# A change to a kernel

A Trainium2 kernel in raw Bass. Each change is traced through the code before it is run; then its result is given, and at the end why.

## The inputs

From the reference program:

~~~python
D_MODEL = 1024
BATCH = 1
SEQ = 512
DEPTH = 1
DEC_BATCH = 8
DEC_SEQ = 4
PAST_LEN = 4096
PAGE_SIZE = 128
MIX_WIDTH = D_MODEL
POOL_WIDTH = MIX_WIDTH // 2
POOL_WINDOWS = (2, 4, 8, 16)
POOL_GROUPS = len(POOL_WINDOWS)
POOL_GROUP_DIM = POOL_WIDTH // POOL_GROUPS
POOL_BUF = max(POOL_WINDOWS) - 1
SGU_WIDTH = MIX_WIDTH - POOL_WIDTH
SGU_HEADS = 4
SGU_HEAD_DIM = SGU_WIDTH // SGU_HEADS
CHUNK = 128
IN_WIDTH = POOL_WIDTH + 2 * SGU_WIDTH
N_EXPERTS = 32
TOP_K = 4
D_FF = D_MODEL
SWIGLU_LIMIT = 7.0
SWIGLU_ALPHA = 1.702
MOE_BLOCK = 128
PLE_DIM = 256
RMS_EPS = 1e-6
LN_EPS = 1e-5
kernel_name = "hybrid_pool_sgu_moe_decoder_step"
_drawn_inputs = setup_inputs
def setup_inputs(seed: int = 0) -> dict:
    key = jax.random.key(seed)
    ks = jax.random.split(key, 32)
    f32 = jnp.float32
    nrm = lambda k, shape, scale: jax.random.normal(k, shape, f32) * scale
    return {
        "x_prompt": nrm(ks[0], (BATCH, SEQ, D_MODEL), 1.0),
        "x_sample": nrm(ks[1], (DEC_BATCH, DEC_SEQ, D_MODEL), 1.0),
        "state_pool": nrm(ks[2], (DEPTH, DEC_BATCH, POOL_BUF, POOL_WIDTH), 1.0),
        "p_prompt": nrm(ks[3], (DEPTH, BATCH, SEQ, PLE_DIM), 1.0),
        "p_sample": nrm(ks[4], (DEPTH, DEC_BATCH, DEC_SEQ, PLE_DIM), 1.0),
        "norm_mix": 1.0 + nrm(ks[5], (DEPTH, D_MODEL), 0.01),
        "w_in": nrm(ks[6], (DEPTH, D_MODEL, IN_WIDTH), D_MODEL ** -0.5),
        "w_pool": nrm(ks[7], (DEPTH, POOL_GROUPS, POOL_GROUP_DIM, POOL_GROUP_DIM), POOL_GROUP_DIM ** -0.5),
        "pool_scale": 1.0 + nrm(ks[8], (DEPTH, POOL_GROUPS, POOL_GROUP_DIM), 0.1),
        "sgu_ln_g": 1.0 + nrm(ks[9], (DEPTH, SGU_HEADS, SGU_HEAD_DIM), 0.01),
        "sgu_ln_b": nrm(ks[10], (DEPTH, SGU_HEADS, SGU_HEAD_DIM), 0.01),
        "sgu_w": nrm(ks[11], (DEPTH, SGU_HEADS, CHUNK, CHUNK), CHUNK ** -0.5),
        "sgu_b": 1.0 + nrm(ks[12], (DEPTH, SGU_HEADS, CHUNK), 0.1),
        "w_out": nrm(ks[13], (DEPTH, MIX_WIDTH, D_MODEL), MIX_WIDTH ** -0.5),
        "norm_ffn": 1.0 + nrm(ks[14], (DEPTH, D_MODEL), 0.01),
        "w_router": nrm(ks[15], (DEPTH, D_MODEL, N_EXPERTS), D_MODEL ** -0.5),
        "b_router": nrm(ks[16], (DEPTH, N_EXPERTS), 0.01),
        "w_up": nrm(ks[17], (DEPTH, N_EXPERTS, D_MODEL, 2 * D_FF), D_MODEL ** -0.5),
        "b_up": nrm(ks[18], (DEPTH, N_EXPERTS, 2 * D_FF), 0.01),
        "w_down": nrm(ks[19], (DEPTH, N_EXPERTS, D_FF, D_MODEL), D_FF ** -0.5),
        "b_down": nrm(ks[20], (DEPTH, N_EXPERTS, D_MODEL), 0.01),
        "w_ple_gate": nrm(ks[21], (DEPTH, D_MODEL, D_MODEL), D_MODEL ** -0.5),
        "w_ple_proj": nrm(ks[22], (DEPTH, PLE_DIM, D_MODEL), PLE_DIM ** -0.5),
        "norm_final": 1.0 + nrm(ks[23], (D_MODEL,), 0.01),
    }
def setup_inputs(seed=0):
    import zlib
    import numpy as np
    out = dict(_drawn_inputs(seed))
    spreads = {}
    factors = {'sgu_ln_g': 19.588,
     'sgu_ln_b': 65.024,
     'b_up': 8.0,
     'b_down': 59.875,
     'norm_final': 194.799,
     'norm_mix': 2.748,
     'norm_ffn': 10.959,
     'b_router': 8.0}
    for name, (base, spread) in spreads.items():
        noise = np.random.default_rng([zlib.crc32(name.encode()), seed]).standard_normal(out[name].shape)
        drawn = base * np.exp(spread * noise) if base else spread * noise
        out[name] = __import__('jax').numpy.asarray(drawn.astype(out[name].dtype))
    for name, factor in factors.items():
        out[name] = (out[name] * factor).astype(out[name].dtype)
    return out
~~~

## The kernel

This version passes the check below. Parts that the changes do not touch are left out, as marked.

~~~python
# ... lines 1 to 3 stand in the diff
F32 = mybir.dt.float32
F32R = mybir.dt.float32r
I32 = mybir.dt.int32
U32 = mybir.dt.uint32
ALU = mybir.AluOpType
ACT = mybir.ActivationFunctionType
AX = mybir.AxisListType
P = 128
RING = 6
SPLIT = 3
UP_CHUNKS = 8
# ... lines 15 to 18 left out
def build(nc, x_prompt, x_sample, state_pool, p_prompt, p_sample, norm_mix, w_in, w_pool, pool_scale,
# ... lines 20 to 22 left out
    SEQ, D = x_prompt.shape[1:]
    DB, DS = x_sample.shape[:2]
    NS = DB * DS
    T = SEQ + NS
    TT = SEQ // P + 1
    LAST = TT - 1
# ... lines 29 to 31 left out
    G = PW // P
# ... lines 33 to 37 left out
    E = w_router.shape[2]
    FF = w_down.shape[2]
# ... lines 40 to 42 left out
    OVER = T * TOPK // P - 1
    NBLK = E + OVER + 2
    LEAD = 16
    SB = LEAD + DS
# ... lines 47 to 52 stand in the diff
    dn_dram = w_down.rearrange("a e (c j p) n -> (a e c) p j n", p=P, j=2)
    ctx = ExitStack()
    with ctx:
        def sb(name, shape, dt=F32, scope=ctx):
            return scope.enter_context(nc.sbuf_tensor(name, shape, dt))
        def sem(name):
            return ctx.enter_context(nc.semaphore(name))
# ... lines 60 to 71 left out
        block_iota = sb("block_iota", [P, NBLK])
# ... lines 73 to 94 stand in the diff
        gates = sb("gates", [P, TT, 4, E])
        with ExitStack() as s:
# ... lines 97 to 135 left out
        with ExitStack() as s:
# ... lines 137 to 144 left out
            with ExitStack() as s2:
# ... lines 146 to 148 left out
                junk = sb("junk", [P, D], scope=s2)
            mix_lo = sb("mix_lo", [P, KD - 1, T], F32R, scope=s)
            xn2 = sb("xn2", [P, D], scope=s)
# ... lines 152 to 158 stand in the diff
                sumB = sb("sumB", [P, EXT], scope=s2)
                diff = sb("diff", [P, T], scope=s2)
                gated = sb("gated", [P, T], scope=s2)
# ... lines 162 to 207 left out
            before = sb("before", [P, P], scope=s)
# ... lines 209 to 216 left out
            expert_iota = sb("expert_iota", [P, E], scope=s)
# ... lines 218 to 226 left out
        with ExitStack() as s:
            w_hi = sb("w_hi", [P, SPLIT, 2 * FF], F32R, scope=s)
            w_lo = sb("w_lo", [P, SPLIT, 2 * FF], F32R, scope=s)
            lin = sb("lin", [P, FF], scope=s)
# ... lines 231 to 235 left out
            glu = sb("glu", [P, FF], scope=s)
            route_tmp = sb("route_tmp", [P, TT, TOPK, E], scope=s)
# ... lines 238 to 245 stand in the diff
            sb("unused_rows", [P, 2, D], scope=s)
# ... lines 247 to 252 left out
            sb("bias_picks", [P, 2, P], scope=s)
# ... lines 254 to 260 left out
        HT = T // 2
# ... lines 262 to 266 left out
        ps = ctx.enter_context(nc.psum_tensor("ps", [P, 8, 512], F32))
# ... lines 268 to 283 left out
        def banks(name):
            n = 2 * (JOB[name] % 4)
            return ps[:, n:n + 2, :]
        h2_banks = ps[:, 4:6, :]
        logits_bank = ps[:, 6, :]
# ... lines 289 to 295 stand in the diff
        def w_out_part(k):
# ... lines 297 to 313 left out
        ld = {n: sem("ld_" + n) for n in (
# ... lines 315 to 317 left out
        s_const = sem("constants_made")
# ... lines 319 to 335 left out
        s_top = sem("tops")
# ... lines 337 to 344 stand in the diff
        s_hi = sem("chunk_hi")
# ... lines 346 to 366 left out
        s_pTp = sem("p_transposed")
# ... lines 368 to 375 stand in the diff
        s_picks = sem("picks_ready")
# ... lines 377 to 383 left out
        s_plep = sem("embedding_done")
        s_ple = sem("embedding_copied")
        s_code = sem("row_codes_ready")
        s_stage = sem("columns_staged")
        s_gather = sem("x_rows_landed")
# ... lines 389 to 395 stand in the diff
        s_act = sem("activation_ready")
# ... lines 397 to 399 left out
        s_y = sem("y_rows_ready")
        s_scat = sem("y_rows_stored")
        s_xzero = sem("x_rows_zeroed")
# ... lines 403 to 429 left out
        gu = ps[:, 0:4, :].rearrange("p a b -> p (a b)")
        dn = ps[:, 4:6, :].rearrange("p a b -> p (a b)")
        tp = ps[:, 6:8, :].rearrange("p a b -> p (a b)")
        def wait_lo(eng, J, s):
            eng.wait_ge(s_lo, STEP_CHUNKS * J + s + 1)
# ... lines 435 to 441 stand in the diff
        def wait_hi(eng, J, s):
            eng.wait_ge(s_hi, STEP_CHUNKS * J + s + 1)
        def wait_split_used(eng, used, J, s):
            if not (isinstance(J, int) and STEP_CHUNKS * J + s < SPLIT):
                eng.wait_ge(used, STEP_CHUNKS * J + s - SPLIT + 1)
# ... lines 447 to 454 left out
        def _(sp):
# ... lines 456 to 507 left out
            def load_dn(J, s, e, c):
                raw_free(J, s)
# ... lines 510 to 516 stand in the diff
                    load_dn(J, 2 * UP_CHUNKS + c, e_dn, c)
            sp.wait_ge(s_mix, 2 * G)
            sp.wait_ge(s_out, 16)
            for t in range(TT):
# ... lines 521 to 523 left out
                if t == LAST:
                    sp.wait_ge(s_outa, 1)
# ... lines 526 to 531 stand in the diff
                if c == FIRST_GATHER:
                    sp.wait_ge(s_gather, 16)
# ... lines 534 to 537 left out
            n_over = sp.value_load(over_i[0:1, 0:1], min_val=0, max_val=OVER)
            with sp.If(n_over > 0):
                with sp.Fori(0, OVER) as b:
                    with sp.If(b < n_over):
                        e_up = sp.value_load(block_expert_i[0:1, bass.ds(b + E, 1)], min_val=0, max_val=E - 1)
# ... lines 543 to 576 left out
        def _(pool):
            chain = [0]
            def link(ins):
                chain[0] += 1
                ins.then_inc(s_pchain, 1)
                pool.wait_ge(s_pchain, chain[0])
# ... lines 583 to 592 left out
            pool.affine_select(out=sgu_w_sb[:], in_=sgu_w_sb[:], compare_op=ALU.is_ge, fill=0.0, base=0,
                               pattern=[[0, G], [-1, P]], channel_multiplier=1).then_inc(s_wpart, 1)
            link(pool.memset(same_seq[:], 1.0))
            link(pool.affine_select(out=same_seq[:], in_=same_seq[:], compare_op=ALU.is_ge, fill=0.0, base=0,
                                    pattern=[[-DS, DB], [0, DS]], channel_multiplier=1))
            pool.affine_select(out=same_seq[:], in_=same_seq[:], compare_op=ALU.is_ge, fill=0.0, base=DS - 1,
                               pattern=[[DS, DB], [0, DS]], channel_multiplier=-1).then_inc(s_wpart, 1)
            pool.memset(ext[:, :, 0:LEAD], 0.0).then_inc(s_ext0, 1)
            pool.memset(ext[:, :, LEAD + SEQ:], 0.0).then_inc(s_ext0, 1)
            link(pool.iota(pos_iota[:], pattern=[[1, LEAD]], base=1, channel_multiplier=0,
                           allow_small_or_imprecise_dtypes=True))
# ... lines 604 to 607 left out
            pool.affine_select(out=before[:], in_=before[:], compare_op=ALU.is_gt, fill=0.0, base=0,
                               pattern=[[1, P]], channel_multiplier=-1).then_inc(s_const, 1)
            pool.iota(expert_iota[:], pattern=[[1, E]], base=0, channel_multiplier=0,
                      allow_small_or_imprecise_dtypes=True).then_inc(s_const, 1)
            pool.iota(slot_iota[:], pattern=[[1, P]], base=0, channel_multiplier=0,
                      allow_small_or_imprecise_dtypes=True).then_inc(s_const, 1)
            pool.iota(block_iota[:], pattern=[[1, NBLK]], base=0, channel_multiplier=0,
                      allow_small_or_imprecise_dtypes=True).then_inc(s_const, 1)
            link(pool.iota(row_code[:], pattern=[[TOPK * P, TT], [1, TOPK]], base=-NO_ROW, channel_multiplier=TOPK,
# ... lines 617 to 627 stand in the diff
# ... lines 628 to 630 left out
            for g in range(G):
# ... lines 632 to 637 left out
                for i in range(g + 1):
# ... lines 639 to 641 left out
                    ins = pool.tensor_tensor(dst[:, lo:EXT], src[:, lo:EXT], src[:, lo - sh:EXT - sh], ALU.add)
# ... lines 643 to 648 left out
# ... lines 649 to 658 stand in the diff
                pool.tensor_tensor(rstd2[:, t:t + 1], var2[:, t:t + 1], half_neg[:, 0:1], ALU.pow).then_inc(s_rstd, 1)
            last_token = pool.to_reg(T - 1)
            last_row = pool.to_reg(T * TOPK - 1)
            def gather(u, col):
                used = u if isinstance(u, int) else pool.to_reg(u)
                pool.wait_ge(s_xzero, 1)
                if not (isinstance(u, int) and u == 0):
                    pool.wait_ge(s_xtp, used)
                for t in range(TT):
                    pool.wait_ge(s_xrow[t], 16)
                pool.indirect_dma_start(x_rows[:], None, xn_dram[:, :], bass.IndirectOffsetOnAxis(ap=col, axis=0),
                                        bounds_check=last_token, oob_is_err=False).then_inc(s_gather, 16)
            def scatter(u):
                ready = u + 1 if isinstance(u, int) else pool.to_reg(u + 1)
                pool.wait_ge(s_y, 1)
                pool.wait_ge(s_stage, ready)
                pool.wait_ge(s_y, ready)
# ... lines 676 to 689 stand in the diff
            with pool.Fori(2, E - 1) as J:
                step(J)
            with pool.If(n_over > 0):
# ... lines 693 to 701 left out
        def _(act):
# ... lines 703 to 762 left out
            for g in range(G):
                name = ("u", g)
                if g == LASTG:
                    act.wait_ge(ld["w_out"], 16)
                    act.wait_ge(s_pout, 16 * POOL_STORES)
                    act.activation(w_out_hi0[:], w_out_a[:, 0], ACT.Copy).then_inc(s_woh, 1)
                    act.activation(w_out_hi1[:], w_out_a[:, 1], ACT.Copy).then_inc(s_woh, 1)
# ... lines 770 to 776 left out
# ... lines 777 to 786 stand in the diff
            def square2(t):
                act.wait_ge(s_outd, t + 1)
# ... lines 789 to 797 stand in the diff
                               accum_out=exp_sum[:, t:t + 1]).then_inc(s_exp, 1)
            bias_high()
            for t in range(TT):
                square2(t)
                if t < LAST:
# ... lines 803 to 805 left out
                    act.activation(h2T[:], h2_banks.rearrange("p a (b n) -> p (a b) n", n=P), ACT.Copy).then_inc(s_h2d, 1)
# ... lines 807 to 813 left out
            def hi_part(J, s):
# ... lines 815 to 818 left out
                act.activation(w_hi[:, s % SPLIT, :], raw[:, slot(s), :], ACT.Copy).then_inc(s_hi, 1)
# ... lines 820 to 824 left out
# ... lines 825 to 832 stand in the diff
            def aT_high(u):
                act.wait_ge(s_atp, u + 1)
                act.activation(aT_hi[:].rearrange("p k n -> p (k n)"), tp, ACT.Copy).then_inc(s_ahi, 1)
            def swish(u):
                act.wait_ge(s_glu, u + 1)
                act.activation(glu[:], glu[:], ACT.Gelu_apprx_sigmoid).then_inc(s_gs, 1)
            def y_out(u, chunks):
                act.wait_ge(s_lused, chunks)
                if not (isinstance(u, int) and u == 0):
                    act.wait_ge(s_scat, 16 * u)
                act.activation(y_rows[:], dn, ACT.Copy).then_inc(s_y, 1)
            def step(J, first=False):
                for x in range(STEP_CHUNKS):
# ... lines 846 to 854 stand in the diff
# ... lines 855 to 861 left out
            act.activation(gatesT[:], gates_banks.rearrange("p a n -> p (a n)")[:, 0:T], ACT.Copy).then_inc(s_gthi, 1)
            act.wait_ge(s_lused, UP_CHUNKS)
# ... lines 864 to 867 left out
            n_over = act.value_load(over_i[0:1, 0:1], min_val=0, max_val=OVER)
# ... lines 869 to 875 left out
            def gate_high(c):
                wait_landed(act, J, STEP_CHUNKS + c)
                act.activation(gate_hi[c][:].rearrange("p j n -> p (j n)"), raw[:, slot(c), :], ACT.Copy).then_inc(s_ghi, 1)
            hi_part(J, UP_CHUNKS)
            hi_part(J, UP_CHUNKS + 1)
            act.wait_ge(s_lused, J * STEP_CHUNKS + UP_CHUNKS)
            aT_high(J)
            y_out(n_over + (E - 2), J * STEP_CHUNKS + UP_CHUNKS)
            hi_part(J, UP_CHUNKS + 2)
            hi_part(J, UP_CHUNKS + 3)
# ... lines 886 to 892 stand in the diff
                               ACT.Copy).then_inc(s_ple, 1)
            gate_high(0)
            gate_high(1)
            ple_out(1)
# ... lines 897 to 905 stand in the diff
                    act.wait_ge(s_gmm, i - 1)
                n = NT[TORD[i]]
                act.activation(x2T_hi[:, i % 2, :, 0:n],
                               x2_bank(i).rearrange("p a (b n) -> p (a b) n", n=P)[:, :, 0:n], ACT.Copy).then_inc(s_x2h, 1)
# ... lines 910 to 946 left out
        def _(pe):
# ... lines 948 to 1054 left out
            for g in range(G):
# ... lines 1056 to 1060 left out
                    gating_products(g)
# ... lines 1062 to 1068 stand in the diff
                last = part == 2 and ks[-1] == KD - 1
                if first:
# ... lines 1071 to 1168 left out
            pe.wait_ge(ld["p"], 32)
            pe.wait_ge(s_outd, LAST)
            for t in range(LAST):
                for k in range(KP):
                    mm = pe.transpose(ps[:, k, t * P:(t + 1) * P], p_sb[:, t, k * P:(k + 1) * P], ident[:])
            mm.then_inc(s_pTp, 1)
            h2_transposes(LAST)
# ... lines 1176 to 1184 stand in the diff
                return mm
# ... lines 1186 to 1193 left out
            mm.then_inc(s_cntp, 1)
# ... lines 1195 to 1201 stand in the diff
                mm.then_inc(s_gTp, 1)
            def over_slots():
                pe.wait_ge(s_y, 2)
# ... lines 1205 to 1219 left out
            def a_transposes(u):
                pe.wait_ge(s_act, u + 1)
                pe.wait_ge(s_xlo, u + 2)
# ... lines 1223 to 1235 stand in the diff
            def lo_products(J, s, out, parts, last):
                wait_lo(pe, J, s)
                for k, (xh, xl, base, width) in enumerate(parts):
                    for c in range(0, width, 512):
# ... lines 1240 to 1264 stand in the diff
                hi_products(J, s, *dn_args(c), fresh=(c == 0))
            def dn_lo(J, s, c):
                lo_products(J, s, *dn_args(c), c == DN_CHUNKS - 1)
            def dn_start(u):
                pe.wait_ge(s_ahi, u + 1)
                pe.wait_ge(s_alo, u + 1)
                if not (isinstance(u, int) and u == 0):
                    pe.wait_ge(s_y, u)
# ... lines 1273 to 1279 stand in the diff
                        dn_lo(J, UP_CHUNKS - 1, DN_CHUNKS - 1)
# ... lines 1281 to 1283 left out
                        over_slots()
# ... lines 1285 to 1291 stand in the diff
                    dn_hi(J, 2 * UP_CHUNKS + c, c)
                    if c > 0:
                        dn_lo(J, 2 * UP_CHUNKS + c - 1, c - 1)
# ... lines 1295 to 1307 stand in the diff
            for c in range(UP_CHUNKS):
                up_hi(0, c, c, late_low=int(c == 0))
# ... lines 1310 to 1312 left out
                    gates_transposes()
# ... lines 1314 to 1321 stand in the diff
            pe.wait_ge(s_route, 1)
            n_over = pe.value_load(over_i[0:1, 0:1], min_val=0, max_val=OVER)
# ... lines 1324 to 1332 left out
            def b_down_sum(j):
                t = BORD[j]
                if j > 0:
# ... lines 1336 to 1346 stand in the diff
            dn_start(J)
            for c in range(DN_CHUNKS):
                dn_hi(J, UP_CHUNKS + c, c)
                if c > 0:
                    dn_lo(J, UP_CHUNKS + c - 1, c - 1)
            dn_lo(J, UP_CHUNKS + DN_CHUNKS - 1, DN_CHUNKS - 1)
            tail_embedding(2)
# ... lines 1354 to 1359 stand in the diff
            b_down_sum(4)
            def x2_transposes(i):
# ... lines 1362 to 1367 stand in the diff
                    pe.wait_ge(s_bd, TT)
# ... lines 1369 to 1372 left out
            def gate_products(i, x, rows, b, w, start=False, stop=False):
                for k in range(KD):
                    cols = slice(b * 512, (b + 1) * 512)
                    mm = pe.matmul(gate_bank(i)[0:rows, b, :], x[:, i % 2, k, 0:rows],
                                   gate_hi[k // 2][:, k % 2, cols] if w == "hi" else gate_lo[:, k, cols],
                                   start=(start and k == 0), stop=(stop and k == KD - 1), skip_group_check=True)
                return mm
            x2_transposes(0)
# ... lines 1381 to 1387 stand in the diff
            gate_products(0, x2T_hi, NS, 0, "lo", stop=True)
# ... lines 1389 to 1409 left out
        def _(dve):
            chain = [0]
            def link(ins):
                chain[0] += 1
                ins.then_inc(s_chain, 1)
                dve.wait_ge(s_chain, chain[0])
# ... lines 1416 to 1427 left out
            def x_low(t):
                dve.wait_ge(s_xh, t + 1)
                cols = slice(t * P, t * P + NT[t])
                ins = dve.tensor_tensor(xTl[:, :, cols], banks(("xT", t)).rearrange("p a (b n) -> p (a b) n", n=P)[:, :, 0:NT[t]],
# ... lines 1432 to 1541 left out
            for h in range(G):
                few = bank(name)[0:NS, h * DS:(h + 1) * DS].rearrange("p (o s) -> p o s", o=1).to_broadcast([NS, DB, DS])
                ins = dve.tensor_tensor(block_w[0:NS, h, :].rearrange("p (b s) -> p b s", b=DB), few, same_seq[0:NS], ALU.mult)
# ... lines 1545 to 1591 left out
            def ranks(t):
# ... lines 1593 to 1597 left out
                link(dve.tensor_reduce(pos[:, t, :], route_tmp[:, t], AX.X, ALU.add))
                dve.tensor_tensor(picks[:, :, t, :], slot_iota[:].rearrange("p (o n) -> p o n", o=1).to_broadcast([P, TOPK, P]),
# ... lines 1600 to 1623 stand in the diff
# ... lines 1624 to 1626 left out
                for b in range(2):
                    x = resid[0:NT[i], i, b * 512:(b + 1) * 512]
                    ins = dve.tensor_tensor(x, x, out_banks(i)[0:NT[i], b, :], ALU.add)
# ... lines 1630 to 1687 left out
            dve.tensor_copy(block_expert[:, 0:E], expert_iota[:])
            lo_part(0, 0)
# ... lines 1690 to 1696 stand in the diff
                ins.then_inc(s_chain, 1)
                dve.wait_ge(s_chain, moe["base"] + moe["n"])
            def stage_scatter(u):
                if not (isinstance(u, int) and u == 0):
                    dve.wait_ge(s_scat, 16 * u)
                return dve.tensor_copy(scatter_col[:], code_of[:, bass.ds(u, 1)])
            def stage(J):
# ... lines 1704 to 1713 stand in the diff
                                  ALU.subtract).then_inc(s_xlo, 1)
            def aT_low(u):
                dve.wait_ge(s_ahi, u + 1)
                dve.tensor_tensor(aT_lo[:].rearrange("p k n -> p (k n)"), tp, aT_hi[:].rearrange("p k n -> p (k n)").bitcast(F32),
# ... lines 1718 to 1729 stand in the diff
                if x == 2:
                    mlink(dve.tensor_reduce(over_block[:], route_tmp[:], AX.X, ALU.add))
# ... lines 1732 to 1754 left out
            def step(J, first=False, second=False, over=False):
                for x in range(STEP_CHUNKS):
# ... lines 1757 to 1767 left out
                    if x == 6:
# ... lines 1769 to 1777 stand in the diff
# ... lines 1778 to 1783 left out
                if c == 6:
# ... lines 1785 to 1814 stand in the diff
# ... lines 1815 to 1817 left out
                dve.tensor_tensor(resid[0:n, t, :], resid[0:n, t, :], pair(BD_BANK[j])[0:n].rearrange("p a n -> p (a n)"),
                                  ALU.add).then_inc(s_bd, 1)
            def gate_low(c):
                dve.wait_ge(s_ghi, c + 1)
                dve.tensor_tensor(gate_lo[:, 2 * c:2 * c + 2, :].rearrange("p j n -> p (j n)"), raw[:, slot(c), :],
                                  gate_hi[c][:].rearrange("p j n -> p (j n)").bitcast(F32), ALU.subtract).then_inc(s_glo, 1)
# ... lines 1824 to 1841 left out
            def combine(i, ks=range(TOPK)):
# ... lines 1843 to 1846 left out
                for k in ks:
                    if k % 2 == 0:
                        dve.wait_ge(s_yk[i % YB][k // 2], 16 * (i // YB + 1))
                    ins = dve.scalar_tensor_tensor(out=x, in0=yk[:, k, :], scalar=topw[0:n, t, k:k + 1], in1=x,
# ... lines 1851 to 1933 left out
~~~

## The check

Each version is built for the chip and then run in the instruction-level simulator with its race detector on. The run must end, and the outputs must be finite and agree with the reference within bounds. A version can fail by a data race, a semaphore race, a deadlock, NaN or inf, wrong values, a read of memory that it has not written, or a refusal by the build. The simulator fills memory that was never written with NaN and refuses most reads of bytes that still belong to an earlier tile.

## Change 1, to the kernel above

~~~diff
--- before.py
+++ after.py
@@ -1,3 +1,4 @@
+import math
 from contextlib import ExitStack
 import concourse.bass as bass
 from concourse import mybir
@@ -47,6 +48,7 @@
     EXT = LEAD + SEQ + DB * SB
     NORM_EPS, LN_EPS = 1e-6, 1e-5
     LIMIT, ALPHA = 7.0, 1.702
+    GLU_LIMIT = LIMIT / (1.0 + math.exp(-ALPHA * LIMIT))
     xn_dram = nc.dram_tensor("xn_rows", [T, D], F32, kind="Internal").ap()
     y4_dram = nc.dram_tensor("expert_rows", [T * TOPK, D], F32, kind="Internal").ap()
     up_dram = w_up.rearrange("a e (c p) n -> (a e c) p n", p=P)
@@ -73,22 +75,23 @@
         block_expert = sb("block_expert", [P, NBLK])
         block_expert_i = sb("block_expert_i", [P, NBLK], I32)
         over_i = sb("over_i", [P, 1], I32)
-        cur_expert = sb("cur_expert", [P, 1])
-        bias_row = sb("bias_row", [P, 1])
         half_neg = sb("half_neg", [P, 16])
         with ExitStack() as s:
             w_out_hi1 = sb("w_out_hi1", [P, D], F32R, scope=s)
+        with ExitStack() as s:
+            bias_rows = sb("bias_rows", [P, FF], scope=s)
         ple0 = sb("ple0", [P, D])
         with ExitStack() as s:
             xTh = sb("xTh", [P, KD, T], F32R, scope=s)
         with ExitStack() as s:
-            bias_hl = sb("bias_hl", [P, 2 * FF + D], F32R, scope=s)
+            up_bias = sb("up_bias", [P, 2 * FF], scope=s)
+            bias_hl = sb("bias_hl", [P, D], F32R, scope=s)
         with ExitStack() as s:
             gate_hi3 = sb("gate_hi3", [P, 2, D], F32R, scope=s)
-        sb("bias_hl_up", [P, 2 * FF])
+        sb("up_bias_kept", [P, 2 * FF])
         with ExitStack() as s:
             junk_t = sb("junk_t", [P, D], scope=s)
-        sb("bias_hl_dn", [P, D])
+        sb("bias_hl_kept", [P, D])
         with ExitStack() as s:
             ple1 = sb("ple1", [P, D], scope=s)
         x_rows = sb("x_rows", [P, D])
@@ -152,7 +155,7 @@
             h2T = sb("h2T", [P, KD, P], scope=s)
             sb("rest_of_junk", [P, 4 * D + KD // 2 * PW - (KD - 1) * T - 2 * D], scope=s)
             with ExitStack() as s2:
-                bias_raw = sb("bias_raw", [P, 2 * FF + D], scope=s2)
+                bias_raw = sb("bias_raw", [P, D], scope=s2)
             with ExitStack() as s2:
                 v_sb = sb("v_sb", [P, TT, SG], scope=s2)
                 sumA = sb("sumA", [P, EXT], scope=s2)
@@ -238,8 +241,7 @@
             over_rows = sb("over_rows", [P, TT, TOPK, OVER + 2], F32R, scope=s)
             over_hits = sb("over_hits", [P, TT, TOPK, OVER + 2], scope=s)
             assert FF >= TT * TOPK * (E + OVER + 2)
-            oh_up = sb("oh_up", [P, P], F32R, scope=s)
-            sb("unused_picks", [P, P], scope=s)
+            sb("unused_picks", [P, 2 * P], scope=s)
             over_picks_b = sb("over_picks_b", [P, 2, TT, P], F32R, scope=s)
         with ExitStack() as s:
             ple_rest = sb("ple_rest", [P, TT - 2, D], scope=s)
@@ -289,7 +291,6 @@
         rank_bank = ps[:, 7, :]
         count_cols = ps[:, 6, 2 * E:3 * E]
         slot_cols = ps[:, 2, 0:E]
-        ple_banks = ps[:, 4:6, :]
         gates_banks = ps[:, 4:6, :]
         def slot(s):
             return (s + 2) % RING
@@ -337,8 +338,12 @@
         s_exp = sem("exps")
         s_mask = sem("masks")
         s_route = sem("routing_ready")
-        s_bias_hi = sem("bias_hi")
-        s_bias = sem("bias_table")
+        s_bias_hi = sem("down_bias_hi")
+        s_bias = sem("down_bias_lo")
+        s_brow = sem("up_bias_rows_landed")
+        s_bg = sem("glu_bias_spread")
+        s_bl = sem("lin_bias_spread")
+        s_clip = sem("lin_clipped")
         s_bzero = sem("bias_table_zeroed")
         s_out = sem("outputs_stored")
         ring = [sem(f"raw_landed_{i}") for i in range(RING)]
@@ -368,8 +373,6 @@
         s_pTd = sem("pT_copied")
         s_slp = sem("slots_summed")
         s_sld = sem("slots_read")
-        s_ple0p = sem("first_embedding_done")
-        s_ple0d = sem("first_embedding_copied")
         s_gTp = sem("gates_transposed")
         s_gTd = sem("gatesT_ready")
         s_overd = sem("over_slots_read")
@@ -389,7 +392,6 @@
         s_xtp = sem("x_transposed")
         s_xhi = sem("xT_hi_ready")
         s_xlo = sem("xT_lo_ready")
-        s_oh = sem("bias_picks_ready")
         s_glu = sem("glu_ready")
         s_lin = sem("lin_ready")
         s_gs = sem("swish_ready")
@@ -435,7 +437,8 @@
         over_sum = ps[:, 4, 0:OVER + 2]
         TORD = (LAST, *range(LAST))
         BORD = (0, LAST, *range(1, LAST))
-        PLE_BANK = {1: 0, 2: 0, 3: 6, 4: 0}
+        PORD = (1, 2, 3, 0, 4)
+        PLE_BANK = {1: 0, 2: 0, 3: 6, 0: 4, 4: 0}
         BD_BANK = (2, 2, 2, 2, 6)
         def pair(n):
             return ps[:, n:n + 2, :]
@@ -510,7 +513,14 @@
                 sp.dma_start(raw[:, slot(s), :].rearrange("p (j n) -> p j n", j=2),
                              dn_dram[bass.ds(e * DN_CHUNKS + c, 1), :, :, :].rearrange(
                                  "a p j n -> p (a j) n")).then_inc(ring[s % RING], 16)
+            b_up_rows = b_up.rearrange("a e (h n) -> (a e) h n", h=2)
+            def load_bias(u, e):
+                if not (isinstance(u, int) and u == 0):
+                    sp.wait_ge(s_bl, sp.to_reg(u))
+                sp.dma_start(bias_rows[:].rearrange("(q r) n -> q r n", r=32)[0:2, 0:1, :].rearrange("q r n -> q (r n)"),
+                             b_up_rows[bass.ds(e, 1), :, :].rearrange("a h n -> (a h) n")).then_inc(s_brow, 16)
             def step(J, e_up, e_dn):
+                load_bias(J + 1, e_up)
                 for c in range(UP_CHUNKS):
                     load_up(J, UP_CHUNKS + c, e_up, c)
                 for c in range(DN_CHUNKS):
@@ -526,6 +536,7 @@
                     load(w_proj_sb[:], w_ple_proj.rearrange("a (k p) n -> p (a k) n", p=P), "ple")
                     for c in range(4):
                         load_up(0, c, 0, c)
+                    load_bias(0, 0)
                 sp.wait_ge(s_xn, TT + t + 1)
                 sp.dma_start(xn_dram[t * P:t * P + NT[t], :], xn2[0:NT[t], :]).then_inc(s_xrow[t], 16)
             for c in range(4, UP_CHUNKS):
@@ -617,11 +628,7 @@
                            allow_small_or_imprecise_dtypes=True))
             for rest in range(NS, P, NS):
                 link(pool.memset(row_code[rest:rest + NS, LAST, :], 0.0))
-            link(pool.iota(bias_row[:], pattern=[[0, 1]], base=0, channel_multiplier=1,
-                           allow_small_or_imprecise_dtypes=True))
-            link(pool.tensor_scalar(bias_row[E:2 * E, :], bias_row[E:2 * E, :], float(E), None, ALU.subtract))
-            pool.tensor_scalar(bias_row[2 * E:P, :], bias_row[2 * E:P, :], 1000.0, None, ALU.add).then_inc(s_const, 1)
-            pool.wait_ge(s_const, 11)
+            pool.wait_ge(s_const, 10)
             for t in range(TT):
                 pool.wait_ge(s_lnv, t + 1)
                 pool.tensor_tensor(ln_rstd[0:NT[t], t, :], ln_var[0:NT[t], t, :], half_neg[0:NT[t], 0:G],
@@ -649,10 +656,8 @@
             pool.memset(x_rows[:], 0.0).then_inc(s_xzero, 1)
             pool.wait_ge(s_xzero, 1)
             pool.wait_ge(s_sum, G)
-            pool.memset(bias_hl[2 * E:P, 0:2 * FF].bitcast(F32), 0.0).then_inc(s_bzero, 1)
+            pool.memset(bias_hl[3 * E:P, :].bitcast(F32), 0.0).then_inc(s_bzero, 1)
             pool.wait_ge(s_bzero, 1)
-            pool.memset(bias_hl[3 * E:P, 2 * FF:].bitcast(F32), 0.0).then_inc(s_bzero, 1)
-            pool.wait_ge(s_bzero, 2)
             pool.wait_ge(s_sum, G)
             for t in range(TT):
                 pool.wait_ge(s_var, TT + t + 1)
@@ -676,14 +681,26 @@
                 pool.indirect_dma_start(y4_dram[:, :], bass.IndirectOffsetOnAxis(ap=scatter_col[:, 0:1], axis=0),
                                         y_rows[:], None,
                                         bounds_check=last_row, oob_is_err=False).then_inc(s_scat, 16)
+            def spread_bias(u):
+                first = isinstance(u, int) and u == 0
+                pool.wait_ge(s_brow, 16 * u + 16 if isinstance(u, int) else pool.to_reg(16 * u + 16))
+                if not first:
+                    pool.wait_ge(s_glu, u if isinstance(u, int) else pool.to_reg(u))
+                pool.partition_broadcast(up_bias[:, 0:FF], bias_rows[0:1, :]).then_inc(s_bg, 1)
+                if not first:
+                    pool.wait_ge(s_lin, u if isinstance(u, int) else pool.to_reg(u))
+                pool.partition_broadcast(up_bias[:, FF:], bias_rows[32:33, :]).then_inc(s_bl, 1)
             def step(J):
+                spread_bias(J + 1)
                 pool.wait_ge(s_stage, J if isinstance(J, int) else pool.to_reg(J))
                 gather(J + 2, gather_col[:, 0:1])
                 scatter(J - 1)
             pool.wait_ge(s_code, 1)
             gather(0, token_of[:, 0:1])
+            spread_bias(0)
             gather(1, token_of[:, 1:2])
             gather(2, token_of[:, 2:3])
+            spread_bias(1)
             step(1)
             pool.wait_ge(s_route, 1)
             n_over = pool.value_load(over_i[0:1, 0:1], min_val=0, max_val=OVER)
@@ -777,10 +794,8 @@
             act.activation(w_out_hi23[:], w_out_a[:, 2:4], ACT.Copy).then_inc(s_woh, 1)
             act.wait_ge(s_mix, 2 * G)
             act.wait_ge(s_out, 16)
-            for i in range(2):
-                act.dma_start(bias_raw[i * E:(i + 1) * E, 0:2 * FF], b_up[0]).then_inc(ld["bias"], 16)
             for i in range(3):
-                act.dma_start(bias_raw[i * E:(i + 1) * E, 2 * FF:], b_down[0]).then_inc(ld["bias"], 16)
+                act.dma_start(bias_raw[i * E:(i + 1) * E, :], b_down[0]).then_inc(ld["bias"], 16)
             for i in range(2):
                 act.wait_ge(ld[("w_out2", "w_out3")[i]], 16)
                 act.activation(w_out_hi_b[:, 2 * i:2 * i + 2], w_out_b[:, 2 * i:2 * i + 2], ACT.Copy).then_inc(s_woh, 1)
@@ -789,9 +804,8 @@
                 act.wait_ge(s_sq, TT + t)
                 act.activation(junk2[:], resid[:, t, :], ACT.Square, accum_out=sq2[:, t:t + 1]).then_inc(s_sq, 1)
             def bias_high():
-                act.wait_ge(ld["bias"], 80)
-                act.activation(bias_hl[0:2 * E, 0:2 * FF], bias_raw[0:2 * E, 0:2 * FF], ACT.Copy)
-                act.activation(bias_hl[0:3 * E, 2 * FF:], bias_raw[0:3 * E, 2 * FF:], ACT.Copy).then_inc(s_bias_hi, 1)
+                act.wait_ge(ld["bias"], 48)
+                act.activation(bias_hl[0:3 * E, :], bias_raw[0:3 * E, :], ACT.Copy).then_inc(s_bias_hi, 1)
             def exponentials(t):
                 act.wait_ge(s_top, t + 1)
                 act.activation(exps[:, t, :], top8[:, t, 0:TOPK], ACT.Exp, bias=neg_max[:, t:t + 1],
@@ -825,8 +839,6 @@
             hi_part(0, 0)
             hi_part(0, 1)
             hi_part(0, 2)
-            act.wait_ge(s_ple0p, 1)
-            act.activation(ple0[:, 512:], ple_banks[:, 1, :], ACT.Copy).then_inc(s_ple0d, 1)
             def xT_high(u):
                 act.wait_ge(s_xtp, u + 1)
                 act.activation(xT_hi[:].rearrange("p k n -> p (k n)"), tp, ACT.Copy).then_inc(s_xhi, 1)
@@ -846,9 +858,6 @@
                     hi_part(J, UP_CHUNKS + x)
                     if x == 0 and first:
                         swish(0)
-                    if x == 1 and first:
-                        act.wait_ge(s_ple0p, 2)
-                        act.activation(ple0[:, 0:512], ple_banks[:, 0, :], ACT.Copy).then_inc(s_ple0d, 1)
                     if x == 2 and not first:
                         y_out(J - 1, STEP_CHUNKS * J + UP_CHUNKS)
                     if x == 4:
@@ -886,7 +895,7 @@
             act.wait_ge(s_act, n_over + E)
             act.wait_ge(s_xlo, n_over + (E + 1))
             def ple_out(t):
-                act.wait_ge(s_plep, t)
+                act.wait_ge(s_plep, PORD.index(t) + 1)
                 if t == 1:
                     act.wait_ge(s_gather, 16 * n_over + 16 * (E + 1))
                 act.activation(ple[t][0:NT[t]], pair(PLE_BANK[t])[0:NT[t]].rearrange("p a n -> p (a n)"),
@@ -897,9 +906,8 @@
             gate_high(2)
             y_out(J, J * STEP_CHUNKS + STEP_CHUNKS)
             gate_high(3)
-            ple_out(2)
-            ple_out(3)
-            ple_out(4)
+            for t in PORD[1:]:
+                ple_out(t)
             def x2_high(i):
                 act.wait_ge(s_x2tp, i + 1)
                 if i >= 2:
@@ -1062,7 +1070,7 @@
                 if g == LASTG - 1:
                     gating_products(LASTG)
             pe.wait_ge(ld["router"], 32)
-            pe.wait_ge(s_const, 11)
+            pe.wait_ge(s_const, 10)
             def out_part(i, ks, part):
                 n = NT[i]
                 first = part == 0 and ks[0] == 0
@@ -1176,9 +1184,9 @@
             for k in range(KP):
                 mm = pe.transpose(ps[:, 3, k * NS:(k + 1) * NS], p_sb[0:NS, LAST, k * P:(k + 1) * P], ident[0:NS, 0:NS])
             mm.then_inc(s_pTp, 1)
-            def embedding(out, t, bs=(0, 1)):
+            def embedding(out, t):
                 pe.wait_ge(ld["ple"], 16)
-                for b in bs:
+                for b in range(2):
                     for k in range(KP):
                         mm = pe.matmul(out[0:NT[t], b, :], pT[:, k, t * P:t * P + NT[t]], w_proj_sb[:, k, b * 512:(b + 1) * 512],
                                        start=(k == 0), stop=(k == KP - 1))
@@ -1195,7 +1203,6 @@
             slots(LAST)
             def gates_transposes():
                 pe.wait_ge(s_gates, 1)
-                pe.wait_ge(s_ple0d, 1)
                 for t in range(TT):
                     mm = pe.transpose(gates_banks[:, t // 4, (t % 4) * P:(t % 4) * P + NT[t]],
                                       gates[0:NT[t], t].rearrange("p g e -> p (g e)"), ident[0:NT[t], 0:NT[t]])
@@ -1223,13 +1230,15 @@
                 for k in range(KD):
                     mm = pe.transpose(tp[:, k * P:(k + 1) * P], lin[:, k * P:(k + 1) * P], ident[:])
                 mm.then_inc(s_atp, 1)
-            def hi_products(J, s, out, parts, fresh=False, late_low=0):
+            def hi_products(J, s, out, parts, fresh=False, late_low=0, lin_free=None):
                 wait_hi(pe, J, s)
                 for xs in (0, 1):
                     if xs == 1 and late_low:
                         pe.wait_ge(s_xlo, late_low)
                     for xh, xl, base, width in parts:
                         for c in range(0, width, 512):
+                            if xs == 0 and c == FF and lin_free is not None:
+                                pe.wait_ge(s_lin, lin_free)
                             mm = pe.matmul(out[:, c:c + 512], (xh, xl)[xs], w_hi[:, s % SPLIT, base + c:base + c + 512],
                                            start=(fresh and xs == 0 and base == 0), stop=False, skip_group_check=True)
                 mm.then_inc(s_hused, 1)
@@ -1240,25 +1249,17 @@
                         mm = pe.matmul(out[:, c:c + 512], xh, w_lo[:, s % SPLIT, base + c:base + c + 512],
                                        start=False, stop=last and k == len(parts) - 1, skip_group_check=True)
                 mm.then_inc(s_lused, 1)
-            def up_bias(u, half):
-                if half == 0:
-                    pe.wait_ge(s_oh, u + 1)
-                for c in range(half * FF, (half + 1) * FF, 512):
-                    pe.matmul(gu[:, c:c + 512], oh_up[:], bias_hl[:, c:c + 512], start=True, stop=False, skip_group_check=True)
             def up_start(u, late_low=False):
                 pe.wait_ge(s_xhi, u + 1)
                 if not late_low:
                     pe.wait_ge(s_xlo, u + 1)
                 pe.wait_ge(s_glu, u)
-                up_bias(u, 0)
-                pe.wait_ge(s_lin, u)
-                up_bias(u, 1)
             def up_args(c):
                 return gu, [(xT_hi[:, c, :], xT_lo[:, c, :], 0, 2 * FF)]
             def dn_args(c):
                 return dn, [(aT_hi[:, 2 * c + j, :], aT_lo[:, 2 * c + j, :], j * D, D) for j in range(2)]
-            def up_hi(J, s, c, late_low=0):
-                hi_products(J, s, *up_args(c), late_low=late_low)
+            def up_hi(J, s, c, late_low=0, lin_free=None):
+                hi_products(J, s, *up_args(c), fresh=(c == 0), late_low=late_low, lin_free=lin_free)
             def up_lo(J, s, c):
                 lo_products(J, s, *up_args(c), c == UP_CHUNKS - 1)
             def dn_hi(J, s, c):
@@ -1273,7 +1274,7 @@
             def step(J, first=False, over=False):
                 up_start(J + 1, late_low=first)
                 for c in range(UP_CHUNKS):
-                    up_hi(J, UP_CHUNKS + c, c, late_low=J + 2 if first and c == 0 else 0)
+                    up_hi(J, UP_CHUNKS + c, c, late_low=J + 2 if first and c == 0 else 0, lin_free=J + 1 if c == 0 else None)
                     if c > 0:
                         up_lo(J, UP_CHUNKS + c - 1, c - 1)
                     elif not first:
@@ -1285,7 +1286,7 @@
                 for c in range(DN_CHUNKS):
                     if c == 0:
                         if first:
-                            pe.wait_ge(s_ple0d, 2)
+                            pe.wait_ge(s_gTd, 1)
                         if over:
                             pe.wait_ge(s_overd, 1)
                         dn_start(J)
@@ -1295,13 +1296,10 @@
                     else:
                         up_lo(J, 2 * UP_CHUNKS - 1, UP_CHUNKS - 1)
                         x_transposes(J + 2)
-            pe.wait_ge(s_bias, 2)
-            pe.wait_ge(s_bzero, 2)
+            pe.wait_ge(s_bias, 1)
+            pe.wait_ge(s_bzero, 1)
             pe.wait_ge(s_sld, 1)
             pe.wait_ge(s_pTd, 2)
-            up_bias(0, 0)
-            up_bias(0, 1)
-            embedding(ple_banks, 0, bs=(1,)).then_inc(s_ple0p, 1)
             pe.wait_ge(s_cntd, 1)
             x_transposes(0)
             pe.wait_ge(s_xhi, 1)
@@ -1314,8 +1312,6 @@
                 if c == UP_CHUNKS - 2:
                     x_transposes(1)
             up_lo(0, UP_CHUNKS - 1, UP_CHUNKS - 1)
-            pe.wait_ge(s_gTd, 1)
-            embedding(ple_banks, 0, bs=(0,)).then_inc(s_ple0p, 1)
             step(0, first=True)
             step(1)
             step(2, over=True)
@@ -1336,11 +1332,13 @@
                     pe.wait_ge(s_bd, j if BD_BANK[j] == 2 else j - 1)
                 for b in range(2):
                     mm = pe.matmul(pair(BD_BANK[j])[0:NT[t], b, :], gatesT[:, t * P:t * P + NT[t]],
-                                   bias_hl[:, 2 * FF + b * 512:2 * FF + (b + 1) * 512], start=True, stop=True)
+                                   bias_hl[:, b * 512:(b + 1) * 512], start=True, stop=True)
                 mm.then_inc(s_bdp, 1)
             def tail_embedding(t):
-                if t > 1:
-                    pe.wait_ge(s_ple, t - 1 if t == 2 else t - 2)
+                if t in (2, 4):
+                    pe.wait_ge(s_ple, PORD.index(t - 2 if t == 4 else 1) + 1)
+                if t == 0:
+                    pe.wait_ge(s_y, n_over + E)
                 embedding(pair(PLE_BANK[t]), t).then_inc(s_plep, 1)
             tail_embedding(1)
             b_down_sum(0)
@@ -1354,6 +1352,7 @@
             b_down_sum(1)
             tail_embedding(3)
             b_down_sum(2)
+            tail_embedding(0)
             tail_embedding(4)
             b_down_sum(3)
             pe.wait_ge(s_ple, 3)
@@ -1362,6 +1361,8 @@
                 t = TORD[i]
                 n = NT[t]
                 pe.wait_ge(s_comb, i + 1)
+                if i == 0:
+                    pe.wait_ge(s_ple, PORD.index(0) + 1)
                 if i >= 2:
                     pe.wait_ge(s_x2l, i - 1)
                 elif i == 1:
@@ -1381,7 +1382,7 @@
             pe.wait_ge(s_x2h, 1)
             pe.wait_ge(s_x2l, 1)
             pe.wait_ge(s_ghi, DN_CHUNKS)
-            pe.wait_ge(s_ple, LAST)
+            pe.wait_ge(s_ple, TT)
             for b in range(2):
                 gate_products(0, x2T_hi, 2 * NS, b, "hi", start=True)
             pe.wait_ge(s_glo, DN_CHUNKS)
@@ -1600,24 +1601,19 @@
                                   pos[:, t, :].rearrange("p (k o) -> p k o", o=1).to_broadcast([P, TOPK, P]),
                                   ALU.is_equal).then_inc(s_picks, 1)
             dve.wait_ge(ld["gain2"], 16)
-            dve.wait_ge(s_const, 11)
+            dve.wait_ge(s_const, 10)
             dve.wait_ge(ld["router"], 32)
             dve.tensor_tensor(w_router_sb[:], w_router_sb[:], gain2T[:].rearrange("p (k o) -> p k o", o=1).to_broadcast([P, KD, E]),
                               ALU.mult).then_inc(s_wr, 1)
             dve.tensor_copy(ones_r[:], ones[:])
             dve.tensor_copy(before_r[:], before[:])
             dve.tensor_tensor(mask0[:, 0, :], ones[:, 0:E], ones[:, 0:E], ALU.subtract)
-            link(dve.tensor_copy(cur_expert[:], expert_iota[:, 0:1]))
-            dve.tensor_scalar(oh_up[:], bias_row[:, 0:1].to_broadcast([P, P]), cur_expert[:, 0:1], None,
-                              ALU.is_equal).then_inc(s_oh, 1)
             w_out_low(4)
             w_out_low(5)
             dve.wait_ge(s_bias_hi, 1)
-            dve.wait_ge(s_bzero, 2)
-            dve.tensor_tensor(bias_hl[E:2 * E, 0:2 * FF], bias_raw[E:2 * E, 0:2 * FF],
-                              bias_hl[E:2 * E, 0:2 * FF].bitcast(F32), ALU.subtract).then_inc(s_bias, 1)
-            dve.tensor_tensor(bias_hl[2 * E:3 * E, 2 * FF:], bias_raw[2 * E:3 * E, 2 * FF:],
-                              bias_hl[2 * E:3 * E, 2 * FF:].bitcast(F32), ALU.subtract).then_inc(s_bias, 1)
+            dve.wait_ge(s_bzero, 1)
+            dve.tensor_tensor(bias_hl[2 * E:3 * E, :], bias_raw[2 * E:3 * E, :],
+                              bias_hl[2 * E:3 * E, :].bitcast(F32), ALU.subtract).then_inc(s_bias, 1)
             for i in range(TT):
                 if i > 0:
                     logits_top(i - 1)
@@ -1690,7 +1686,6 @@
             dve.wait_ge(s_xhi, 1)
             dve.tensor_tensor(xT_lo[:].rearrange("p k n -> p (k n)"), tp, xT_hi[:].rearrange("p k n -> p (k n)").bitcast(F32),
                               ALU.subtract).then_inc(s_xlo, 1)
-            LINKS = 1
             moe = {"base": 0, "n": 0}
             def mlink(ins):
                 moe["n"] += 1
@@ -1704,10 +1699,6 @@
                 dve.wait_ge(s_gather, 16 * J + 48)
                 dve.tensor_copy(gather_col[:], token_of[:, bass.ds(J + 3, 1)])
                 stage_scatter(J).then_inc(s_stage, 1)
-            def bias_picks(u):
-                mlink(dve.tensor_copy(cur_expert[:], block_expert[:, bass.ds(u, 1)]))
-                dve.tensor_scalar(oh_up[:], bias_row[:, 0:1].to_broadcast([P, P]), cur_expert[:, 0:1], None,
-                                  ALU.is_equal).then_inc(s_oh, 1)
             def xT_low(u):
                 dve.wait_ge(s_xhi, u + 1)
                 dve.tensor_tensor(xT_lo[:].rearrange("p k n -> p (k n)"), tp, xT_hi[:].rearrange("p k n -> p (k n)").bitcast(F32),
@@ -1718,12 +1709,18 @@
                                   ALU.subtract).then_inc(s_alo, 1)
             def clamps(u, chunks):
                 dve.wait_ge(s_lused, chunks)
-                dve.tensor_scalar(glu[:], gu[:, 0:FF], LIMIT, None, ALU.min).then_inc(s_glu, 1)
-                dve.tensor_scalar(lin[:], gu[:, FF:], LIMIT, -LIMIT, ALU.min, ALU.max).then_inc(s_lin, 1)
+                dve.wait_ge(s_bg, u + 1)
+                dve.tensor_tensor(glu[:], gu[:, 0:FF], up_bias[:, 0:FF], ALU.add).then_inc(s_glu, 1)
+                dve.wait_ge(s_bl, u + 1)
+                dve.scalar_tensor_tensor(out=lin[:], in0=gu[:, FF:], scalar=1.0, in1=up_bias[:, FF:], op0=ALU.add,
+                                         op1=ALU.add).then_inc(s_lin, 1)
+            def clip(u):
+                dve.wait_ge(s_lin, u + 1)
+                dve.tensor_scalar(lin[:], lin[:], 1.0 + LIMIT, 1.0 - LIMIT, ALU.min, ALU.max).then_inc(s_clip, 1)
             def activation(u):
                 dve.wait_ge(s_gs, u + 1)
-                dve.wait_ge(s_lin, u + 1)
-                dve.scalar_tensor_tensor(out=lin[:], in0=lin[:], scalar=1.0, in1=glu[:], op0=ALU.add,
+                dve.wait_ge(s_clip, u + 1)
+                dve.scalar_tensor_tensor(out=lin[:], in0=glu[:], scalar=GLU_LIMIT, in1=lin[:], op0=ALU.min,
                                          op1=ALU.mult).then_inc(s_act, 1)
             over_cmp = route_tmp[:].rearrange("p t k e -> p (t k) e")[:, 0:OVER + 2, :]
             def over_routing(x):
@@ -1769,9 +1766,9 @@
                         stage(J)
                     if x == 9:
                         clamps(J + 1, STEP_CHUNKS * J + 2 * UP_CHUNKS)
-                        bias_picks(J + 2)
+                        xT_low(J + 2)
                     if x == 10:
-                        xT_low(J + 2)
+                        clip(J + 1)
                 activation(J + 1)
             moe["base"] = chain[0]
             for c in range(1, UP_CHUNKS):
@@ -1785,30 +1782,23 @@
                     dve.wait_ge(s_gthi, 1)
                     dve.tensor_tensor(gatesT[E:2 * E, :], gates_banks[E:2 * E].rearrange("p a n -> p (a n)")[:, 0:T],
                                       gatesT[E:2 * E, :].bitcast(F32), ALU.subtract).then_inc(s_gTd, 1)
-                if c == 3:
-                    bias_picks(1)
                 if c == 5:
                     mlink(dve.tensor_tensor(route_tmp[:], chosen[:],
                                             over_from[:].rearrange("p (o a e) -> p o a e", o=1, a=1).to_broadcast([P, TT, TOPK, E]),
                                             ALU.mult))
             clamps(0, UP_CHUNKS)
             xT_low(1)
+            clip(0)
             step(0, first=True)
             step(1, second=True)
             step(2, over=True)
-            before_steps = moe["base"] + moe["n"] - 3 * LINKS
             dve.wait_ge(s_route, 1)
             n_over = dve.value_load(over_i[0:1, 0:1], min_val=0, max_val=OVER)
             with dve.Fori(3, E - 1) as J:
-                moe["base"] = J * LINKS + before_steps
-                moe["n"] = 0
                 step(J)
-                assert moe["n"] == LINKS
             with dve.If(n_over > 0):
                 with dve.Fori(0, OVER) as b:
                     with dve.If(b < n_over):
-                        moe["base"] = (b + (E - 1)) * LINKS + before_steps
-                        moe["n"] = 0
                         step(b + (E - 1))
             J = n_over + (E - 1)
             def b_down_add(j):
~~~

### Trace

1. Hunks in order.
   - `GLU_LIMIT` added.
   - SBUF: `cur_expert`, `bias_row`, `oh_up` go. `bias_rows` [P, FF] opens over `ple0`, and `up_bias` [P, 2FF] and `bias_hl` [P, D] share the old `bias_hl` span. `bias_raw` shrinks.
   - Semaphores: `s_ple0p`, `s_ple0d`, `s_oh` go; `s_brow`, `s_bg`, `s_bl`, `s_clip` come.
   - Banks: `PORD` added, tile 0's embedding moves to the tail in banks 4-5.
   - SP: `load_bias`. Pool: constant count 11 to 10, one memset fewer, `spread_bias`.
   - ACT: `b_up` loads go (80 to 48), embedding copies follow `PORD`.
   - PE: the one-hot bias matmul goes, `fresh` on up chunk 0, `lin_free`, new waits in the tail.
   - DVE: bias add, `clip`, new `activation`, `xT_low` one trip earlier, `LINKS` removed.

2. Arithmetic. Before: g = min(x, 7), g·sigmoid(1.702g), lin clipped to ±7, plus 1. Now the gelu takes unclipped x and the result is capped with `GLU_LIMIT` = 7/(1+exp(-1.702·7)). Does the cap equal the clamp? x·sigmoid(1.702x) rises for positive x and is at most 0 for negative x, so the min acts exactly when x > 7. Lin: gu + 1 + bias clipped to `1.0 + LIMIT, 1.0 - LIMIT` = [-6, 8], the same as clip(±7) + 1. Values agree. Each DVE instruction in `clamps` has one PSUM input (`gu`) and one from SBUF, within the PSUM page's one-PSUM-input limit.

3. PSUM start. The bias matmul used to carry `start=True` on the four `gu` banks. Now `up_hi` passes `fresh=(c == 0)`, and xs=0, base=0 gives `start` once each for c = 0, 512, 1024, 1536, one bank each; xs=1 accumulates. The first matmul per bank clears. Columns FF and up must not be overwritten while DVE reads lin: `if xs == 0 and c == FF and lin_free is not None: pe.wait_ge(s_lin, lin_free)`, with J+1 for block J+1, and `up_start` waits `s_glu`. Block 0 has no such wait, but banks 0-3 are freed by `s_sld` and `s_pTd`, which stay. Closed.

4. Bias loading. `load_bias` writes partitions 0 and 32: (q r) with r=32, q = 0, 1; r of count 1 merges with n since a row is 1024 elements. Source: two runs of 1024 of expert e, glu half first, matching `gu[:, 0:FF]`. Both broadcast inputs, `bias_rows[0:1]` and `[32:33]`, are rows this DMA writes. Semaphore: load u waits `s_bl` >= u, so spread u-1 has consumed the former 16; only one load is in flight and `16*u + 16` has one meaning. `s_bl` also stands for the glu broadcast before it: each Q7 core does its share of one instruction before the next. The Trainium skill does not say whether the cross-partition broadcast takes an input starting at partition 32; a small risk remains.

5. `up_bias` handshake. `spread_bias(u)` waits `s_glu` >= u before the glu half and `s_lin` >= u before the lin half, so `clamps(u-1)` has read both. `clamps(u)` waits `s_bg` >= u+1 and `s_bl` >= u+1. For u=0: no wait by Pool, DVE waits 1. For u=1: `s_glu` 1 from `clamps(0)`. For u=E-1=31: Pool step 30. Closed.

6. Deadlock on the Pool queue? spread(0) follows gather(0), whose `s_xrow` stores SP issues without waiting on `s_bl`; `load_bias(0, 0)` is issued in the `LAST` trip. SP step 0 waits `s_bl` 1, met by spread(0). spread(1) follows gather(2), which needs `s_xtp` 2, PE's `x_transposes(1)` during block 0, then `s_lin` 1. Pool step 1: spread(2) needs `load_bias(2)` (SP step 1, `s_bl` 2) and `clamps(1)` in DVE step 0; then gather(3) with `s_stage` 1 from stage(0). PE needs gather(3) only after the up products of its step 1, later than `clamps(1)`. Middle trip J: gather(J+2) waits `clamps(J)`, of DVE step J-1, while PE asks for it in step J. No cycle. The Pool lines for overflow blocks are left out, so their calls cannot be traced.

7. `xT_low(J + 2)` at x == 9, before `clip`: can it block? It needs `xT_high`, which needs `x_transposes(J + 2)`. PE issues those just after `up_lo` of chunk 15, which `clamps(J+1)` already waited for as `12J + 16`. The gather is covered by step 6. ACT's place for `xT_high` is left out; even behind chunk 19 it needs chunk 16 used, whose low part belongs to DVE trip 8. No cycle appears.

8. In-place chain on DVE: `clamps` writes `lin`, `clip` waits `s_lin` u+1, `activation` waits `s_clip` u+1 and `s_gs` u+1. Removed `bias_picks` was the one link counted by `LINKS` = 1, so the dynamic steps hold no `mlink` and dropping `moe` resets there is consistent.

9. Overlaps. `gate_hi3` covers `up_bias`: ACT has waited `s_act, n_over + E`, after the last clamp. `ple0` covers `bias_rows`: the same wait, since the last clamp waited the last `s_bl`. `xTh` covers `up_bias`: Pool waited `s_job` for PE's last projection, `("u", G - 1)`, as did the memset formerly on these columns. `w_out_hi1` also lies under `bias_rows`, and `load_bias(0, 0)` is now earlier than any former `ple0` write. Is PE done reading it? SP waits `s_outa` 1 in the `LAST` trip, and `s_xn` TT+LAST from the former trip. The line raising `s_outa` is left out; its guard sits before these new-weight loads, which suits it but is not proof. This stays a possible race.

10. `bias_hl`: rows 0-95 are loaded (3·16 = 48), the low part is in rows 64-95, and the memset covers 96-127. `s_bias` 1 and `s_bzero` 1 match single increments. `s_const` loses one increment, 11 to 10.

11. Tail. `s_plep` order on PE is 1, 2, 3, 0, 4 = `PORD`; ACT copies in the same order. tail(2) waits `s_ple` 1 for bank 0; tail(4) waits 2, tile 2's copy. tail(0) uses banks 4-5, the `dn` banks: it waits `s_y, n_over + E`, the last `y_out`, which ACT issues before `ple_out(2)`. `b_down_sum(4)` in bank 6 follows `s_ple` 3, tile 3. `x2_transposes(0)` waits 4, and the gate products wait TT = 5, reached by five copies. No cycle: ACT never needs tail(0) before `y_out`. Omitted final reads of `ple` consume gate products at the latest, ordered by `s_ple` TT on PE; an earlier read would not show.

12. Early banks 4-5: `gates_transposes` loses `s_ple0d` 1, but the embedding it guarded is gone. dn(0) waits `s_gTd` 1, after DVE's subtraction from `gates_banks`, itself after `s_gthi`. Closed.

13. Weighing: no certain fault was found. The riskiest new access is the `bias_rows` load over `w_out_hi1`, apparently held by `sp.wait_ge(s_outa, 1)`; next comes the broadcast from partition 32. The forecast is a pass, with a data race as the main alternative.

Verdict before the run: it passes the check (chance of passing: 75 in 100).

### Result

The version was refused by the build.

~~~text
AssertionError: Cannot rearrange SBTensorHandle or PSumTensorHandle across different partitions
  line 1921, in kernel: build(nc, *args)
  line 457, in build: @block.sync
  line 539, in _: load_bias(0, 0)
  line 520, in load_bias: sp.dma_start(bias_rows[:].rearrange("(q r) n -> q r n", r=32)[0:2, 0:1, :].rearrange("q r n -> q (r n)"),
~~~

## Trying a fix

The build stops at `load_bias(0, 0)`: a rearrange may not regroup the partition dimension of an `SBTensorHandle` or a `PSumTensorHandle`. In `bias_rows[:].rearrange("(q r) n -> q r n", r=32)`, which change 1 added, the 128 partitions are split into 4 groups of 32, and `[0:2, 0:1, :]` is meant to select partitions 0 and 32. Step 4 accepted these addresses without asking whether the split can be built. The repair has to reach the same two rows by partition slices. One DMA per half does that: `32 * h` is 0 or 32, and the source columns start at 0 or FF, so each side is one row of FF elements. Each load then raises `s_brow` by 32, so the wait in `spread_bias` must become `32 * u + 32`. The rearranges of on-chip tensors at the other printed places keep `p` as their first dimension.

~~~diff
--- before.py
+++ after.py
@@ -514,10 +514,11 @@
                              dn_dram[bass.ds(e * DN_CHUNKS + c, 1), :, :, :].rearrange(
                                  "a p j n -> p (a j) n")).then_inc(ring[s % RING], 16)
-            b_up_rows = b_up.rearrange("a e (h n) -> (a e) h n", h=2)
+            b_up_rows = b_up.rearrange("a e n -> (a e) n")
             def load_bias(u, e):
                 if not (isinstance(u, int) and u == 0):
                     sp.wait_ge(s_bl, sp.to_reg(u))
-                sp.dma_start(bias_rows[:].rearrange("(q r) n -> q r n", r=32)[0:2, 0:1, :].rearrange("q r n -> q (r n)"),
-                             b_up_rows[bass.ds(e, 1), :, :].rearrange("a h n -> (a h) n")).then_inc(s_brow, 16)
+                for h in range(2):
+                    sp.dma_start(bias_rows[32 * h:32 * h + 1, :],
+                                 b_up_rows[bass.ds(e, 1), h * FF:(h + 1) * FF]).then_inc(s_brow, 16)
             def step(J, e_up, e_dn):
                 load_bias(J + 1, e_up)
@@ -684,5 +685,5 @@
             def spread_bias(u):
                 first = isinstance(u, int) and u == 0
-                pool.wait_ge(s_brow, 16 * u + 16 if isinstance(u, int) else pool.to_reg(16 * u + 16))
+                pool.wait_ge(s_brow, 32 * u + 32 if isinstance(u, int) else pool.to_reg(32 * u + 32))
                 if not first:
                     pool.wait_ge(s_glu, u if isinstance(u, int) else pool.to_reg(u))
~~~

No partition regrouping is left in `load_bias`. Both DMAs of load u follow the wait for `s_bl`, so only one pair is in flight and the full `32 * u + 32` means that both rows have landed. No space changes. The build stopped before the Pool code, so a fault in `partition_broadcast` from partition 32, or a race of `bias_rows` with `w_out_hi1`, could still show. A pass is somewhat more likely than not. Chance of passing: 57 in 100.

The patched version failed with a data race.

~~~text
RaceCondition: Serialization hazard (Pool instruction with Q7 core 2 reading SBUF partitions 32-47 then Pool instruction with Q7 core 0 reading SBUF partitions 32-47): the earlier instruction completes at semaphore $209 >= 16 and engine Pool has only waited for $209 >= 0 when the current instruction issues; two Q7 cores both reading, or both writing, the same 16 SBUF partitions at the same time can corrupt data and hang the Pool engine (seen on trn2 hardware). Make the Pool engine wait for the earlier instruction's completion before it issues the current one.
Earlier instruction:
[cut]
~~~

### A second try, on top of the first

The first cause was right: the build now succeeds, and a race that it hid shows. Core 0 reading partitions 32-47 fits only the broadcast from `bias_rows[32:33, :]`; core 2 and `$209 >= 16`, with nothing waited for, fit `gather(0)`, issued just before `spread_bias(0)`. The rest is cut, so that pairing is likely, not printed. Change 1 put the broadcast among the gathers. Pool must wait for `s_gather` 16 before `spread_bias(0)` and, after `gather(2)`, 48 before `spread_bias(1)`. For `spread_bias(J + 1)` the wait `s_lin` >= J+1 suffices: `clamps(J)` follows `stage(J - 1)`, which waited for `s_gather` 16J+32 and, for J > 1, `s_scat` 16(J-1). The reverse order needs a wait too: nothing holds the next gather behind the broadcast, so `spread_bias` must end by waiting for `s_bl` u+1.

~~~diff
--- before.py
+++ after.py
@@ -692,4 +692,5 @@
                     pool.wait_ge(s_lin, u if isinstance(u, int) else pool.to_reg(u))
                 pool.partition_broadcast(up_bias[:, FF:], bias_rows[32:33, :]).then_inc(s_bl, 1)
+                pool.wait_ge(s_bl, u + 1 if isinstance(u, int) else pool.to_reg(u + 1))
             def step(J):
                 spread_bias(J + 1)
@@ -699,7 +700,9 @@
             pool.wait_ge(s_code, 1)
             gather(0, token_of[:, 0:1])
+            pool.wait_ge(s_gather, 16)
             spread_bias(0)
             gather(1, token_of[:, 1:2])
             gather(2, token_of[:, 2:3])
+            pool.wait_ge(s_gather, 48)
             spread_bias(1)
             step(1)
~~~

Every added wait is for work that Pool has already issued, so none closes a cycle. Both orders of gather and broadcast are then held, the later ones through DVE's waits. What remains is one more register in the Pool loop, the left-out overflow calls, and a race of `bias_rows` with `w_out_hi1` or of the remaining tail that this fault may have hidden. A pass is somewhat more likely than not. Chance of passing: 62 in 100.

The patched version passed the check.

The last run confirms that both rearrangement and core hazard are cured for the check; the patched version was not run on a chip. The three new waits were not tested singly. Given up is overlap: a gather can no longer be issued while the lin broadcast runs, and `spread_bias(0)` and `spread_bias(1)` wait for the gathers before them. The Pool calls for overflow blocks are in left-out lines, so the ordering there cannot be checked from the page. One correction: the first try says "Both DMAs of load u follow the wait for `s_bl`", but load 0 skips it, since no earlier bias load stands in `bias_rows`.

## Why change 1 failed

The build's rule is that an on-chip handle's partition dimension may not be regrouped. Whether the split or the later merge raises the assertion is not stated. Before the change the up biases were loaded into plain row slices, `bias_raw[i * E:(i + 1) * E, 0:2 * FF]`, and no such view existed.

The build error hid a second fault. The GPSIMD page of the Trainium skill says that consecutive Pool instructions are no barrier between Q7 cores. In a Pool compute instruction the cores are counted from the operand's start partition, so one that starts at row 32 is read there by another core than usual. Where a neighbour in the queue reaches the same 16 partitions through a different core, both reading or both writing, a completion wait or an explicit drain is needed between the two, whichever comes first. Before the change the printed Pool code had no instruction between the gathers that read from a shifted start partition.

On a chip. The build refuses this version, so no program exists and nothing reaches a chip.

The trace in hindsight. Step 4 checked which addresses the load reaches, treating the view as a plain array, and never asked whether it can be built. `bias_rows` is `[P, FF]` in SBUF and r is a partition factor. The SBUF page of the Trainium skill says that an operand's partitions come from dim 0 alone, and its DMA page advises separate DMAs or blocking on the DRAM side. Both made this operand the one to question.

Step 4 also argued that each Q7 core does its share of one instruction before the next. That holds for its use there, where `s_bl` also stands for the glu broadcast, but it does not order two different cores that meet on the same partitions, which no step asked about. Step 6 followed the Pool queue for deadlock alone, so the neighbouring gathers were not compared with the broadcasts.

Step 13 ranked the broadcast from partition 32 second, and that is where the hidden fault lay, though the doubt was whether such an input is accepted, which the last run shows it is. Its first risk, the `bias_rows` load over `w_out_hi1`, was not reported by the passing run.

To carry over. When a change adds a DMA whose SBUF side is a rearranged handle, check whether the rearrange splits or merges dim 0; use separate dim-0 slices instead. When a Pool instruction starts at a partition other than 0, compare which Q7 core serves each row with its neighbours in the queue, and where two different cores meet on the same 16 partitions, both reading or both writing, look for a wait on the earlier instruction's completion or an explicit drain before the later one issues.
